# A change to a kernel

A Trainium2 kernel in raw Bass. Each change is traced through the code before it is run; then its result is given, and at the end why.

## The inputs

From the reference program:

~~~python
D_MODEL = 1024
BATCH = 1
SEQ = 128
DEPTH = 2
DEC_BATCH = 1
DEC_SEQ = 512
PAST_LEN = 128
GRID_W = 64
EPS = 1e-6
HG_HEADS = 4
HG_DK = 64
HG_DV = 64
HG_QK = HG_HEADS * HG_DK
HG_VW = HG_HEADS * HG_DV
HG_CHUNK = 64
MLA_HEADS = 8
MLA_Q_LORA = 256
MLA_KV_LORA = 128
MLA_NOPE = 64
MLA_ROPE = 32
MLA_V = 64
MLA_SCALE = (MLA_NOPE + MLA_ROPE) ** -0.5
MLA_QBLOCK = 128
ROPE_THETA = 10000.0
RW_HEADS = 4
RW_N = 64
RW_W = RW_HEADS * RW_N
RW_DECAY_LORA = 64
RW_AAA_LORA = 64
RW_GATE_LORA = 128
RW_LN_EPS = 64e-5
D_MIX = HG_VW + MLA_HEADS * MLA_V + RW_W
HG_COLS = 3 * HG_QK + 2 * HG_VW
MLA_COLS = MLA_Q_LORA + MLA_KV_LORA + MLA_ROPE
RW_COLS = 3 * RW_W + 2 * RW_DECAY_LORA + 2 * RW_AAA_LORA + RW_GATE_LORA
IN_COLS = HG_COLS + MLA_COLS + RW_COLS
D_FF = 2816
N_EXPERTS = 8
TOP_K = 2
D_FF_EXPERT = 1024
N_DENSE = (DEPTH + 1) // 2
N_MOE = DEPTH // 2
kernel_name = 'hybrid_hgrn2_mla_rwkv7_diffusion_step'
~~~

The reference program's inputs, by name, type and shape:

~~~text
x_prompt: float32 [1, 128, 1024]
x_sample: float32 [1, 512, 1024]
c: float32 [1, 1024]
cache_mla_ckv: float32 [1, 2, 128, 128]
cache_mla_kpe: float32 [1, 2, 128, 32]
state_hgrn: float32 [1, 2, 2, 4, 64, 64]
state_rwkv: float32 [1, 2, 2, 4, 64, 64]
c_ctx: float32 [1024]
w_mod: float32 [2, 1024, 6144]
b_mod: float32 [2, 6144]
norm_w: float32 [2, 4, 1024]
w_in: float32 [2, 1024, 2848]
w_out: float32 [2, 1024, 1024]
hgrn_lb: float32 [2, 2, 256]
hgrn_gnorm: float32 [2, 256]
mla_q_norm: float32 [2, 256]
mla_w_uq: float32 [2, 256, 768]
mla_kv_norm: float32 [2, 128]
mla_w_ukv: float32 [2, 128, 1024]
rwkv_mu: float32 [2, 2, 1152]
rwkv_w0: float32 [2, 2, 256]
rwkv_w2: float32 [2, 2, 64, 256]
rwkv_a0: float32 [2, 2, 256]
rwkv_a2: float32 [2, 2, 64, 256]
rwkv_g2: float32 [2, 128, 256]
rwkv_k_k: float32 [2, 256]
rwkv_k_a: float32 [2, 256]
rwkv_r_k: float32 [2, 4, 64]
rwkv_ln_w: float32 [2, 256]
rwkv_ln_b: float32 [2, 256]
ffn_w1: float32 [1, 1024, 2816]
ffn_w3: float32 [1, 1024, 2816]
ffn_w2: float32 [1, 2816, 1024]
moe_router: float32 [1, 1024, 8]
moe_router_b: float32 [1, 8]
moe_w1: float32 [1, 8, 1024, 1024]
moe_w3: float32 [1, 8, 1024, 1024]
moe_w2: float32 [1, 8, 1024, 1024]
~~~

## The kernel

This version passes the check below. Parts that the changes do not touch are left out, as marked.

~~~python
from contextlib import ExitStack
import numpy as np
import concourse.bass as bass
from concourse import mybir
F32 = mybir.dt.float32
F32R = mybir.dt.float32r
U32 = mybir.dt.uint32
I32 = mybir.dt.int32
ALU = mybir.AluOpType
ACT = mybir.ActivationFunctionType
AX = mybir.AxisListType
P = 128
D = 1024
KD = D // P
SEQ, LAT, PAST = 128, 512, 128
T = SEQ + LAT
NT = T // P
HALF = T // 2
GROUPS = ((0, SEQ), (SEQ, T))
DEPTH = 2
# ... lines 21 to 26 left out
FF = 2816
KF = FF // P
NE = 8
# ... lines 30 to 33 left out
RING = 4
PAIR = 2 * KD * P
MOD_PAIRS = 6 * D // P // 2
IN_TILES = 20
IN_PAIRS = IN_TILES // 2 + 2
OUT_PAIRS = D // P // 2
UP_PAIRS = KF
DOWN_PAIRS = KF * KD // 16
EXP_UP, EXP_DOWN = D // P, D // P // 2
FFN_PAIRS = [UP_PAIRS + DOWN_PAIRS, NE * (EXP_UP + EXP_DOWN)]
BLOCKS = (2 * T - NE) // P + NE
# ... lines 45 to 48 left out
    return b * UP_GROUPS + max(b - 1, 0) * DOWN_GROUPS + i
def down_group(b, i):
    return min(b + 2, BLOCKS) * UP_GROUPS + b * DOWN_GROUPS + i
GROUP_ORDER = sorted([(up_group(b, i), b, 2 * i) for b in range(BLOCKS) for i in range(UP_GROUPS)]
                     + [(down_group(b, i), b, EXP_UP + 2 * i) for b in range(BLOCKS) for i in range(DOWN_GROUPS)])
STAGES = [("mod", 0, MOD_PAIRS), ("in", 0, IN_PAIRS), ("mod", 1, MOD_PAIRS), ("out", 0, OUT_PAIRS), ("ffn", 0, FFN_PAIRS[0]),
          ("in", 1, IN_PAIRS), ("out", 1, OUT_PAIRS), ("ffn", 1, FFN_PAIRS[1])]
# ... lines 56 to 62 stand in the diff
PJ_KPE, PJ_KPR, PJ_HV = 36, 37, 38
SQUARES = (F0, 24, F0, H0)
HG_QB, HG_QF, HG_KF, HG_KB, HG_ATT, HG_S = 2, 4, 6, 8, 10, 14
HG_T, HG_K0, HG_MASK, HG_TOK = (40, 42), 44, 46, (50, 52)
HG_GROUPS = ((0, 3), (3, NT))
# ... lines 68 to 73 stand in the diff
C_LEV = 3 * P
C_STR = C_LEV + 14 * P
C_INC = C_STR + 2 * P
C_COS = C_INC + 2 * P
C_SIN = C_COS + LAT
C_RANK = C_SIN + LAT
# ... lines 80 to 82 left out
V_LBL = V_BMOD + 48
# ... lines 84 to 99 left out
W_CKV = W_G2 + 256
# ... lines 101 to 104 left out
NW = W_RT + KD * NE
# ... lines 106 to 114 left out
EVENTS = {
    **{n: 16 for n in ("sw_in", "hg_out", "ckv_out", "kpe_out", "rw_out")},
# ... lines 117 to 134 left out
    **{n: 0 for n in ("rt_mm", "rt_x", "rt_e", "rt_g", "rt_t", "rt_tf", "rt_b", "rt_bf", "rt_hi", "rt_lo", "rt_lm", "rt_lf", "ff_hi", "ff_lo")},
    "ff_g": KF,
}
STEPS = {
    "hg_dve": ("pj_d", "hg_osq", "hg_ms"), "hg_act": ("pj_a", "hg_rt", "hg_sg"), "hg_pe": ("hv_mm", "hg_om"),
    "ml_dve": ("ml_sq", "ml_ms", "ml_rc", "ml_c", "ml_kp"), "ml_pe": ("ml_ss", "ml_bc"),
    "rw_dve": ("rw_sh", "rw_sq", "rw_ms", "rw_b", "rw_bf", "rw_ysq", "rw_vs", "rw_done"),
# ... lines 142 to 147 left out
def build(nc, stream, const_d, vec_d, sw_d, x_d, c_d, y_d, ckv_d, kpe_d, hg_d, rw_d):
    with ExitStack() as ctx:
# ... lines 150 to 152 left out
        ring = sb("ring", RING * PAIR)
        x = sb("x", KD * T)
        work_at = nc.sbuf_base
        W = sb("work", SLOTS * T)
        sw_at = nc.sbuf_base
        sw = sb("sw", NW)
        const = sb("const", NC_)
        vec = sb("vec", DEPTH * NV)
        cs = sb("cs", 2 * KD)
        modv = sb("modv", 96)
        lbt = sb("lbt", 24)
        place = sb("place", 24)
        wend = sb("wend", 20)
# ... lines 166 to 173 stand in the diff
        HR = nc.alloc_sbuf_tensor_at("hi_r", [P, HIS * PAIR], F32R, offset=work_at + B_HI * 4)
        ps = ctx.enter_context(nc.psum_tensor("ps", [P, 8, 512], F32))
        xs_d = nc.dram_tensor("moe_x", [BLOCKS * P, D], F32, kind="Internal").ap()
        ys_d = nc.dram_tensor("moe_y", [BLOCKS * P, D], F32, kind="Internal").ap()
        sems = {}
        def S(name, j=0):
            name = STEP_OF[name][0] if name in STEP_OF else name
            if (name, j) not in sems:
                sems[name, j] = ctx.enter_context(nc.semaphore(f"{name}_{j}" if j else name))
            return sems[name, j]
        def at(name, l, n):
            if name in STEP_OF:
                return l * STEP_OF[name][2] + STEP_OF[name][1] + n
            return l * EVENTS.get(name, 1) + n
        pair_in = [S("pair_in", j) for j in range(RING)]
        pair_used = S("pair_used")
        acc_done = [S("acc_done", u) for u in range(2)]
        acc_free = [S("acc_free", u) for u in range(2)]
        w_hi = [S("w_hi", u) for u in range(2)]
        w_lo = [S("w_lo", u) for u in range(2)]
# ... lines 194 to 196 left out
            g = (3 * d + RW_SETS.index(pair)) * 5 + lev
            return g if l == 0 and g < MOD_PAIRS else -1
        def slot(i, n=1):
            return W[:, i * T:(i + n) * T]
        def slot_r(i):
            return WR[i // KD][:, i % KD * T:(i % KD + 1) * T]
# ... lines 203 to 208 stand in the diff
        def raw_lo(n, count=1):
            i, j = divmod(n % RAW, RING)
            return RR[i][:, j * PAIR:(j + count) * PAIR]
        def w_high(n, count=1):
            return HR[:, n % HIS * PAIR:(n % HIS + count) * PAIR]
        def moving(ap, k):
            return ap.rearrange("p (u k f) -> p u k f", u=4, k=KD)[:, :, k, :]
        x_hi, x_low, g_hi, g_low = (SR[:, i * KD * P:(i + 1) * KD * P] for i in range(4))
        def block_x(b):
            return W[:, B_X + b % 2 * D:B_X + (b % 2 + 1) * D]
        def block_y(b):
            return W[:, B_Y + b % 2 * D:B_Y + (b % 2 + 1) * D]
        block_g, block_a = W[:, B_G:B_G + D], W[:, B_A:B_A + D]
        small = W[:, 49 * T:50 * T]
        place_i = small[:, 0:2 * NT].bitcast(I32)
        owner_i = small[0:1, 16:16 + BLOCKS].bitcast(I32)
# ... lines 225 to 230 left out
        def ml_scores(n):
            return ps[:, 2 * (n % 2):2 * (n % 2) + 2, 0:HALF]
        ml_turned, ml_out, ml_feat = ps[:, 4:6, :], ps[:, 6, 0:VD + 1], ps[:, 7, :].rearrange("p (g t) -> p g t", g=4)
        def halves(ap):
            return ap.rearrange("p (a b) -> p a b", a=2)
# ... lines 236 to 239 left out
        def acc(u):
            return ps[:, 2 * u:2 * u + 2, 0:HALF]
        factor = wend[:]
        ident, ones, blk = C(C_ID), C(C_ONE), C(C_BLK)
# ... lines 244 to 247 left out
        acc0 = [sum(ACC_LAYER[:l]) for l in range(DEPTH)]
        split0 = [sum(SPLIT_LAYER[:l]) for l in range(DEPTH)]
        block = ctx.enter_context(nc.Block())
        @block.sync
        def _(sp):
            def load(j, n):
                sp.dma_start(ring[:, j * PAIR:(j + 1) * PAIR], stream[n]).then_inc(pair_in[j], 16)
# ... lines 255 to 257 left out
            with sp.Fori(0, groups) as i:
                for j in range(RING):
                    sp.wait_ge(pair_used, i * RING + (j + 1))
                    load(j, i * RING + (RING + j))
            for n in range(RING + groups * RING, PAIRS):
                sp.wait_ge(pair_used, n - RING + 1)
# ... lines 264 to 291 left out
        def _(pool):
            for l in range(DEPTH):
# ... lines 294 to 297 left out
                if l == 0:
# ... lines 299 to 302 left out
                    for b in range(BLOCKS):
                        nc.gpsimd.dma_start(xs_d[b * P:(b + 1) * P, :], zero).then_inc(S("xs_zero"), 16)
            at_ = bass.IndirectOffsetOnAxis
            pool.wait_ge(S("xs_zero"), 16 * BLOCKS)
            pool.wait_ge(S("rt_slot"), at("rt_slot", 0, 1))
            for c in range(NT):
                pool.wait_ge(S("tok_ok"), c + 1)
                for i in range(2):
                    col = i * NT + c
                    nc.gpsimd.indirect_dma_start(xs_d, at_(ap=place_i[:, col:col + 1], axis=0),
                                                 W[:, B_TOK + c * D:B_TOK + (c + 1) * D], None).then_inc(S("xs_out"), 16)
            pool.wait_ge(S("ys_out", 0), (BLOCKS + 1) // 2 * 16)
            pool.wait_ge(S("ys_out", 1), BLOCKS // 2 * 16)
# ... lines 316 to 322 left out
        def _(pe):
            mm = nc.tensor.matmul
            def take(n, groups=0):
                pe.wait_ge(pair_in[n % RING], groups * 16 + 16 * (n // RING + 1))
            def pair_is_used(bank=7):
                mm(ps[:, bank, 508:510], ident, cs[:, 0:2], start=True, stop=True).then_inc(pair_used, 1)
            def product(u, s, outs, stat, mov, more=0, ready=None):
                pe.wait_ge(w_hi[u], more + (s + 1))
                hi, lo = part(u, 0), part(u, 1)
                for k in range(KD):
                    if ready is not None:
                        pe.wait_ge(ready[0], ready[1] + (k + 1))
                    for x_ in range(2):
                        for i, out in enumerate(outs):
                            mm(out, stat(hi, k), mov(x_, k, i), start=(k == 0 and x_ == 0), stop=False)
                pe.wait_ge(w_lo[u], more + (s + 1))
                for k in range(KD):
                    for i, out in enumerate(outs):
                        last = mm(out, stat(lo, k), mov(0, k, i), start=False, stop=(k == KD - 1))
                return last
            def gemm_pair(a, s, x_hi, x_lo, more=0, ready=None):
                for u in range(2):
                    pe.wait_ge(acc_free[u], more + a) if a else None
                    product(u, s, [ps[:, 2 * u + hf, 0:HALF] for hf in range(2)],
                            lambda w, k: w[:, k * P:(k + 1) * P],
                            lambda lo, k, hf: slot_r((x_hi, x_lo)[lo] + k)[:, hf * HALF:(hf + 1) * HALF],
                            more, ready if u == 0 else None).then_inc(acc_done[u], 1)
                pair_is_used()
            def mod_products(n, bank, ks, groups=0):
                for k in ks:
                    if k == 0:
                        take(n, groups)
                    base = (n % RING) * PAIR + k * 256
                    last = mm(ps[0:2, bank, 0:256], cs[:, 2 * k:2 * k + 2], ring[:, base:base + 256],
# ... lines 357 to 359 left out
            def mod_turn(bank, row):
                for j in range(2):
                    last = pe.transpose(ps[:, bank, 256 + 2 * j:258 + 2 * j], row[:, j * P:(j + 1) * P], ident[0:2, 0:2])
                last.then_inc(S("mod_col"), 1)
            def modulation():
                pe.wait_ge(S("cs_ok"), 1)
                pe.wait_ge(S("const_in"), 16)
                def turn(i, j):
                    pe.wait_ge(S("mod_cp"), i * RING + (j + 1))
                    pair_is_used(4 + j)
                    mod_turn(4 + j, mod_row)
                with pe.Fori(0, MOD_PAIRS // RING) as i:
                    for j in range(RING):
                        pe.wait_ge(S("mod_out"), i * RING + (j - 1)) if j > 1 else None
                        mod_products(j, 4 + j, range(KD // 2), groups=i)
                        if j:
                            turn(i, j - 1)
                        mod_products(j, 4 + j, range(KD // 2, KD), groups=i)
                    turn(i, RING - 1)
            def norm_sums(l, w):
                src = SQUARES[w]
                for k in range(KD):
                    pe.wait_ge(S("n_sq"), at("n_sq", l, w * KD + k + 1))
                    for hf in range(2):
                        last = mm(ps[:, 4 + hf, 0:HALF], ones, slot(src + k)[:, hf * HALF:(hf + 1) * HALF],
                                  start=(k == 0), stop=(k == KD - 1))
                last.then_inc(S("n_sum"), 1)
            def spread(rows, bank, first, step):
                for c in range(NT):
                    stat = factor[:, first + step * c:first + step * c + 1].to_broadcast([P, rows.stop - rows.start])
                    for a, b in ((2 * P, HALF), (HALF, 3 * P)) if c == 2 else ((c * P, (c + 1) * P),):
                        hf, col = divmod(a, HALF)
                        last = mm(ps[rows, bank + hf, col:col + b - a], stat, ident[:, a - c * P:b - c * P],
                                  start=True, stop=True)
                return last
            def head_sums(src0, sig, n, l):
# ... lines 396 to 406 left out
            def projection(l):
                a0, s0 = acc0[l], split0[l]
                for t in range(IN_TILES // 2):
                    gemm_pair(a0 + t, s0 + t, X_HI, H0, ready=(S("n_lo"), at("n_lo", l, 0)) if t == 0 else None)
                t = IN_TILES // 2
                gemm_pair(a0 + t, s0 + t, X_HI, H0)
                s_ = s0 + t + 1
                for u in range(2):
                    pe.wait_ge(w_hi[u], s_ + 1)
                    pe.wait_ge(w_lo[u], s_ + 1)
                for c in range(NT):
                    for k in range(KD):
                        u, j = divmod(k, KD // 2)
                        for w_, x_ in ((0, X_HI), (0, H0), (1, X_HI)):
                            last = mm(ps[:, 4 + c // 2, (c % 2) * 256:(c % 2) * 256 + 256],
                                      slot_r(x_ + k)[:, c * P:(c + 1) * P],
                                      part(u, w_)[:, j * 256:(j + 1) * 256],
                                      start=(k == 0 and w_ == 0 and x_ == X_HI), stop=(k == KD - 1 and w_ == 1))
                last.then_inc(S("hv_mm"), 1)
                pair_is_used()
            def transposes(src0, bank0, sig):
                for i in range(2 * NT):
                    c, p = divmod(i, 2)
                    last = pe.transpose(ps[:, bank0 + i // 4, (i % 4) * P:(i % 4 + 1) * P],
                                        slot(src0 + p)[:, c * P:(c + 1) * P], ident)
# ... lines 432 to 499 left out
            def mla(l):
                pe.wait_ge(S("sw_in"), at("sw_in", l, 16))
# ... lines 502 to 539 left out
                for c in range(6):
                    if c >= 4:
                        pe.wait_ge(S("ml_vf"), at("ml_vf", l, c - 3))
                    src = sw[:, W_CKV:W_CKV + PAST] if c == 5 else slot(PJ_CKV)[:, c * P:(c + 1) * P]
# ... lines 544 to 593 left out
            def rwkv(l):
# ... lines 595 to 622 left out
                for d in range(2):
# ... lines 624 to 747 left out
                    for c in range(NT):
# ... lines 749 to 755 left out
                        for h in range(HEADS):
                            p, e = divmod(h, 2)
# ... lines 758 to 770 left out
            def out_projection(l):
                for t in range(OUT_PAIRS):
                    gemm_pair(acc0[l] + IN_TILES // 2 + 1 + t, split0[l] + IN_PAIRS + t, O_HI, H0,
                              ready=(S("o_lo"), at("o_lo", l, 0)) if t == 0 else None)
            def dense_ffn(l):
                n0 = FIRST["ffn", l]
                a0 = acc0[l] + IN_TILES // 2 + 1 + OUT_PAIRS
                s0 = split0[l] + IN_PAIRS + OUT_PAIRS
                groups = UP_PAIRS // RING
                with pe.Fori(0, groups) as i:
                    for j in range(RING):
                        gemm_pair(a0 + j, s0 + j, X_HI, H0, more=i * RING,
                                  ready=(S("n_lo"), at("n_lo", l, KD)) if j == 0 else None)
                for j in range(groups * RING, UP_PAIRS):
# ... lines 785 to 808 stand in the diff
                for k in range(KD):
                    pe.wait_ge(S("n_lo"), at("n_lo", 1, KD + k + 1))
                    for w_, x_ in ((0, MOE_X_HI), (0, MOE_X_LO), (1, MOE_X_HI)):
                        for hf in range(2):
                            last = mm(ps[0:NE, 4 + hf, 0:HALF], rt[w_][:, k * NE:(k + 1) * NE],
                                      slot_r(x_ + k)[:, hf * HALF:(hf + 1) * HALF],
                                      start=(k == 0 and w_ == 0 and x_ == MOE_X_HI), stop=(k == KD - 1 and w_ == 1))
                last.then_inc(S("rt_lm"), 1)
                def tokens(c):
                    if c >= 2:
                        pe.wait_ge(S("tok_ok"), c - 1)
                    for k in range(KD):
                        last = pe.transpose(ps[:, 2 * (c % 2) + k // 4, (k % 4) * P:(k % 4 + 1) * P],
                                            slot(H0 + k)[:, c * P:(c + 1) * P], ident)
# ... lines 823 to 825 left out
                for c in range(NT):
                    last = pe.transpose(ps[:, 6, c * NE:(c + 1) * NE], slot(53)[0:NE, c * P:(c + 1) * P],
                                        ident[0:NE, 0:NE])
# ... lines 829 to 836 left out
                for c in range(NT):
                    for a in range(c + 1, NT):
                        mm(ps[:, 7, a * NE:(a + 1) * NE], ones, chunk(c), start=False, stop=(c == NT - 2))
                for c in range(NT):
                    last = mm(ps[:, 7, 64:64 + NE], ones, chunk(c), start=(c == 0), stop=(c == NT - 1))
                last.then_inc(S("rt_rank"), 1)
            def moe():
                def turn_x(b):
# ... lines 845 to 848 left out
                    for k in range(KD):
                        last = pe.transpose(ps[:, 6 + k // 4, (k % 4) * P:(k % 4 + 1) * P],
                                            block_x(b)[:, k * P:(k + 1) * P], ident)
                    last.then_inc(S("x_turn"), 1)
                def turn_g(b):
                    pe.wait_ge(S("x_hi"), min(b + 2, BLOCKS))
                    pe.wait_ge(S("x_lo"), min(b + 2, BLOCKS))
# ... lines 856 to 886 left out
                for b in range(BLOCKS):
                    up(b)
                    if b + 1 < BLOCKS:
# ... lines 890 to 893 left out
                down(BLOCKS - 1)
            def moe_out():
                for c in range(NT):
# ... lines 897 to 899 left out
                    for k in range(KD):
                        last = pe.transpose(ps[:, 2 * (c % 2) + k // 4, (k % 4) * P:(k % 4 + 1) * P],
                                            W[:, B_Y0 + c * D + k * P:B_Y0 + c * D + (k + 1) * P], ident)
                    last.then_inc(S("f_turn"), 1)
            for l in range(DEPTH):
                if l == 0:
                    modulation()
                norm_sums(l, 0)
                projection(l)
                hgrn(l)
                mla(l)
                rwkv(l)
                out_projection(l)
                norm_sums(l, 1)
                norm_sums(l, 2)
                if l == 0:
                    dense_ffn(l)
                    norm_sums(l, 3)
                else:
                    router()
                    moe()
                    moe_out()
        @block.scalar
        def _(sc):
            act = nc.scalar.activation
            def copy(dst, src):
                return act(dst, src, ACT.Copy)
            def square(k, w):
                s = slot(F0 + k) if w % 2 else x[:, k * T:(k + 1) * T]
                act(slot(SQUARES[w] + k), s, ACT.Square).then_inc(S("n_sq"), 1)
            def evict(t, a, w):
                sc.wait_ge(acc_done[0], a + t + 1)
                copy(halves(slot(F0 + 2 * t)), acc(0)).then_inc(acc_free[0], 1)
                if t:
                    sc.wait_ge(acc_free[0], a + t)
                    square(2 * t - 2, w)
                    sc.wait_ge(acc_free[1], a + t)
                    square(2 * t - 1, w)
            def x_part(k, w, l):
                sc.wait_ge(S("n_mod"), at("n_mod", l, w // 2 * KD + k + 1))
                hi = MOE_X_HI if w == 2 and l % 2 else X_HI
                copy(slot_r(hi + k), slot(H0 + k)).then_inc(S("n_hi"), 1)
            def split_pair(n, a, s, groups=0, more=0):
                sc.wait_ge(pair_in[n % RING], groups * 16 + 16 * (n // RING + 1))
                for u in range(2):
# ... lines 945 to 950 stand in the diff
                    sc.wait_ge(S("x_in"), 16)
                elif w % 2:
                    end = acc0[l] + (IN_TILES // 2 + 1 + OUT_PAIRS if w == 1 else ACC_LAYER[l])
                    sc.wait_ge(acc_free[0], end)
                    sc.wait_ge(acc_free[1], end)
                for k in range(0 if pre else KD - 2, KD):
                    if w == 2:
                        sc.wait_ge(S("n_x"), at("n_x", l, k + 1))
                    elif w == 0 and l:
                        sc.wait_ge(S("n_x"), at("n_x", l - 1, KD + k + 1))
                    square(k, w)
                sc.wait_ge(S("n_ms"), at("n_ms", l, w + 1))
                act(slot(53), slot(53), ACT.Sqrt).then_inc(S("n_rt"), 1)
                if pre:
                    if w == 0:
# ... lines 966 to 977 left out
            def projection(l):
                a0 = acc0[l]
                n0, s0 = FIRST["in", l], split0[l]
                for t in range(IN_TILES // 2):
                    split_pair(n0 + t, a0 + t, s0 + t)
                    sc.wait_ge(acc_done[0], a0 + t + 1)
                    copy(halves(slot(16 + 2 * t)), acc(0)).then_inc(acc_free[0], 1)
                for t in range(IN_TILES // 2, IN_PAIRS):
                    split_pair(n0 + t, a0 + t, s0 + t)
                sc.wait_ge(acc_done[0], a0 + IN_TILES // 2 + 1)
                copy(halves(slot(PJ_KPE))[64:96], acc(0)[64:96]).then_inc(acc_free[0], 1)
                sc.wait_ge(S("hv_mm"), at("hv_mm", l, 1))
                copy(slot(PJ_HV, 2)[:, 0:1024].rearrange("p (a b) -> p a b", a=2), ps[:, 4:6, :])
                copy(slot(PJ_HV, 2)[:, 1024:1280], ps[:, 6, 0:256]).then_inc(S("pj_a"), 1)
            def hgrn(l):
# ... lines 993 to 998 left out
                for d in range(2):
                    sc.wait_ge(S("hg_tr"), at("hg_tr", l, d + 1))
                    copy(slot(HG_TOK[d], 2)[:, 0:1024].rearrange("p (a b) -> p a b", a=2), ps[:, 3 * d:3 * d + 2, :])
                    copy(slot(HG_TOK[d], 2)[:, 1024:1280], ps[:, 3 * d + 2, 0:256]).then_inc(S("hg_kt"), 1)
# ... lines 1003 to 1005 left out
            def mla(l):
# ... lines 1007 to 1015 left out
                for h in range(MH):
# ... lines 1017 to 1019 left out
                    copy(ml_q[0:QK, h, 0:SEQ], ps[0:QK, 2 * u + 1, 0:SEQ]).then_inc(S("ml_qa"), 1)
# ... lines 1021 to 1035 left out
                def features(j):
                    sc.wait_ge(S("ml_ft"), at("ml_ft", l, j + 1))
                    copy(tiles(2, 4)[:, :, j * P:(j + 1) * P], ml_feat).then_inc(S("ml_ff"), 1)
                exponent(0)
                for n in range(MH * NT):
# ... lines 1041 to 1046 left out
                    if n < MH:
                        copy(out[:, 0:P], ml_turned[:, 0, 0:P]).then_inc(S("ml_pt"), 1)
                    else:
                        copy(out[:, 0:512], ml_turned[:, 0])
                        copy(out[:, 512:640], ml_turned[:, 1, 0:P]).then_inc(S("ml_pt"), 1)
# ... lines 1052 to 1054 left out
            def rwkv(l):
# ... lines 1056 to 1071 left out
                for d in range(2):
# ... lines 1073 to 1090 left out
                    for pair in RW_SETS:
                        for c in pair:
# ... lines 1093 to 1095 left out
                            copy(slot(51)[:, 256 * (c % 2):256 * (c % 2) + 256], ps[:, 6, 256:512]).then_inc(S("rw_atf"), 1)
                        for lev in range(5):
                            g = mod_group(l, d, pair, lev)
                            if g >= 0:
                                mod_rows(7, MOD_PAIRS + g)
                                sc.wait_ge(S("mod_col"), MOD_PAIRS + g + 1)
                                copy(mod_raw[:, 4 * g:4 * g + 4], ps[:, 7, 256:260]).then_inc(S("mod_out"), 1)
                        for c in pair:
                            sc.wait_ge(S("rw_gt"), at("rw_gt", l, NT * d + c + 1))
                            copy(akv[:, c], ps[:, 6, 0:256])
                            copy(gt[:, c], ps[:, 6, 256:512]).then_inc(S("rw_gtf"), 1)
                sc.wait_ge(S("rw_vs"), at("rw_vs", l, 1))
                act(factor, factor, ACT.Sqrt).then_inc(S("rw_rs"), 1)
            def moe():
                def turned(b):
                    sc.wait_ge(S("x_turn"), b + 1)
                    copy(x_hi, ps[:, 6:8, :].rearrange("p a b -> p (a b)")).then_inc(S("x_hi"), 1)
                def high(g):
# ... lines 1114 to 1116 left out
                    for i in range(2):
                        n = 2 * g + i
                        copy(w_high(n), raw(n)).then_inc(S("e_hi"), 1)
# ... lines 1120 to 1125 left out
                def out(b, i):
                    sc.wait_ge(S("e_used"), down_group(b, i) + 1)
                    if b >= 2 and i == 0:
                        sc.wait_ge(S("ys_out", b % 2), 16 * (b // 2))
                    copy(block_y(b)[:, i * 512:(i + 1) * 512], ps[:, 4 + i, :]).then_inc(S("e_y"), 1)
# ... lines 1131 to 1133 left out
                def g_turned(b):
                    sc.wait_ge(S("g_turn"), b + 1)
                    copy(g_hi, ps[:, 6:8, :].rearrange("p a b -> p (a b)")).then_inc(S("gt_hi"), 1)
# ... lines 1137 to 1139 left out
                for b in range(BLOCKS):
# ... lines 1141 to 1149 left out
                    for i in range(2):
                        high(up_group(b + 1, i) if b + 1 < BLOCKS else down_group(b, i))
# ... lines 1152 to 1156 left out
                for i in range(2):
                    out(BLOCKS - 1, i)
                store(BLOCKS - 1)
                junk = W[:, B_G:B_G + D]
                for c in range(NT):
                    sc.wait_ge(S("f_sum"), c + 1)
                    act(junk, W[:, B_Y0 + c * D:B_Y0 + (c + 1) * D], ACT.Square, accum_out=st8[:, c:c + 1]).then_inc(S("f_sq"), 1)
                    sc.wait_ge(S("f_ms"), c + 1)
                    act(st8[:, c:c + 1], st8[:, c:c + 1], ACT.Sqrt).then_inc(S("f_rt"), 1)
            def mod_rows(bank, g, more=0):
                sc.wait_ge(S("mod_row"), more + (g + 1))
                copy(mod_row, ps[0:2, bank, 0:256]).then_inc(S("mod_cp"), 1)
            for l in range(DEPTH):
                if l == 0:
                    sc.dma_start(cs[:], c_d).then_inc(S("c_in"), 16)
# ... lines 1172 to 1174 left out
                    sc.dma_start(sw[:], sw_d[0]).then_inc(S("sw_in"), 16)
                    sc.wait_ge(S("c_in"), 16)
                    act(cs[:], cs[:], ACT.Silu).then_inc(S("cs_ok"), 1)
# ... lines 1178 to 1180 left out
                    with sc.Fori(0, MOD_PAIRS // RING) as i:
                        for j in range(RING):
                            mod_rows(4 + j, j, i * RING)
                            sc.wait_ge(S("mod_col"), i * RING + (j + 1))
                            copy(W[:, bass.ds(i * (4 * RING) + (48 * T + 512 + 4 * j), 4)], ps[:, 4 + j, 256:260]
                                 ).then_inc(S("mod_out"), 1)
                norm(l, 0)
                projection(l)
                hgrn(l)
                sc.wait_ge(S("hg_fin"), at("hg_fin", l, 2))
                sc.dma_start(hg_d[l], fin[:]).then_inc(S("hg_out"), 16)
                mla(l)
# ... lines 1193 to 1201 stand in the diff
                    split_pair(FIRST["out", l] + t, a + t, s0 + t)
                    if t == 0:
                        for k in range(KD):
                            copy(slot_r(O_HI + k), slot(H0 + k)).then_inc(S("o_hi"), 1)
                    evict(t, a, 1)
                sc.drain()
                norm(l, 1)
                norm(l, 2)
                a = acc0[l] + IN_TILES // 2 + 1 + OUT_PAIRS
                n0, s0 = FIRST["ffn", l], split0[l] + IN_PAIRS + OUT_PAIRS
                if l % 2 == 0:
                    for j in range(UP_PAIRS):
                        split_pair(n0 + j, a + j, s0 + j)
                        sc.wait_ge(acc_done[0], a + j + 1)
# ... lines 1216 to 1224 stand in the diff
                        sc.wait_ge(S("tok_t"), c + 1)
                        copy(W[:, B_TOK + c * D:B_TOK + (c + 1) * D].rearrange("p (a b) -> p a b", a=2),
                             ps[:, 2 * (c % 2):2 * (c % 2) + 2, :]).then_inc(S("tok_ok"), 1)
                    sc.wait_ge(S("rt_x"), at("rt_x", 0, 1))
                    s5 = slot(51)[:, 3 * NT:4 * NT]
                    act(s5, s5, ACT.Exp).then_inc(S("rt_e"), 1)
                    moe()
# ... lines 1232 to 1237 stand in the diff
            tt, ts, stt, cp = v.tensor_tensor, v.tensor_scalar, v.scalar_tensor_tensor, v.tensor_copy
            def done(name, l=0):
                ve.drain()
                ve.sem_inc(S(name), 1)
            def setup():
                ve.wait_ge(S("vec_in"), 16)
                lo, hi = V(0, V_LBL, 4), V(0, V_LBL + 4, 4)
                tt(lbt[:, 16:20], lo, hi, ALU.max)
                ve.drain()
                tt(lbt[:, 0:4], lo, lbt[:, 16:20], ALU.subtract)
                tt(lbt[:, 4:8], hi, lbt[:, 16:20], ALU.subtract).then_inc(S("lb_x"), 1)
# ... lines 1249 to 1271 left out
                done("mod_ok", l)
            def split_pair(n, s, more=0):
                for u in range(2):
                    split_tile(n, s, u, more)
            def split_tile(n, s, u, more=0):
                ve.wait_ge(w_hi[u], more + (s + 1))
# ... lines 1278 to 1283 stand in the diff
                ve.wait_ge(S("n_sum"), at("n_sum", l, w + 1))
                ts(halves(slot(53)), ps[:, 4:6, 0:HALF], 1.0 / D, EPS, ALU.mult, ALU.add).then_inc(S("n_ms"), 1)
                ve.wait_ge(S("n_rt"), at("n_rt", l, w + 1))
                v.reciprocal(slot(53), slot(53))
                ve.drain()
                if w % 2 == 0:
                    for k in range(KD):
                        tt(slot(XRAW + k), x[:, k * T:(k + 1) * T], slot(53), ALU.mult).then_inc(S("n_h"), 1)
                    hi, lo = (MOE_X_HI, MOE_X_LO) if w == 2 and l % 2 else (X_HI, H0)
                    for k in range(KD):
                        ve.wait_ge(S("n_hi"), at("n_hi", l, w // 2 * KD + k + 1))
                        x_lo(k, hi, "n_lo", lo)
                    return
                tt(slot(F0), slot(F0), slot(53), ALU.mult)
                for k in range(KD):
                    ve.drain()
                    if k + 1 < KD:
                        tt(slot(F0 + k + 1), slot(F0 + k + 1), slot(53), ALU.mult)
                    for g, (a, b) in enumerate(GROUPS):
                        col = 2 * ((2 if w == 1 else 5) * KD + k) + g
                        xs = x[:, k * T + a:k * T + b]
                        last = stt(xs, slot(F0 + k)[:, a:b], modv[:, col:col + 1], xs, ALU.mult, ALU.add)
                    last.then_inc(S("n_x"), 1)
            def projection(l):
                a0 = acc0[l]
                n0, s0 = FIRST["in", l], split0[l]
                for t in range(IN_TILES // 2):
                    split_pair(n0 + t, s0 + t)
                    ve.wait_ge(acc_done[1], a0 + t + 1)
                    cp(halves(slot(17 + 2 * t)), acc(1)).then_inc(acc_free[1], 1)
                for t in range(IN_TILES // 2, IN_PAIRS):
                    split_pair(n0 + t, s0 + t)
                ve.wait_ge(acc_done[1], a0 + IN_TILES // 2 + 1)
                cp(halves(slot(PJ_KPR))[64:96], acc(1)[64:96]).then_inc(acc_free[1], 1)
                done("pj_d", l)
                ve.wait_ge(S("pj_a"), at("pj_a", l, 1))
            def head_rsqrt(dst, scale, add, op, ms, rt, n, l):
# ... lines 1321 to 1324 left out
                for p in range(2):
                    last = tt(halves(slot(dst + p)), halves(slot(dst + p)), ps[:, 4 + 2 * p:6 + 2 * p, 0:HALF], ALU.mult)
                return last
            def hgrn(l):
# ... lines 1329 to 1335 left out
                if l:
                    ve.wait_ge(S("xs_zero"), 16 * BLOCKS)
# ... lines 1338 to 1379 left out
                for step in range(8):
                    for c in range(NT):
                        n = NT * step + c
                        ve.wait_ge(S("hg_s"), at("hg_s", l, n + 1))
                        src = ps[:, 2 * (n % 3):2 * (n % 3) + 2, 0:256].rearrange("p e (s t) -> p e s t", s=2)
# ... lines 1385 to 1421 left out
            def mla(l):
# ... lines 1423 to 1426 left out
                raw, part, tmp = (slot(s)[64:96] for s in (PJ_KPE, PJ_KPR, 22))
# ... lines 1428 to 1445 left out
                stt(halves(slot(PJ_CKV)), halves(slot(PJ_CKV)), V(l, V_KVN), ps[:, 6:8, 0:HALF], ALU.mult, ALU.mult).then_inc(S("ml_c"), 1)
# ... lines 1447 to 1459 left out
                for c in range(6):
                    ve.wait_ge(S("ml_v"), at("ml_v", l, c + 1))
                    cp(ml_v[:, c, :, 0:VD], ps[:, c % 4, :].rearrange("p (h v) -> p h v", h=MH)).then_inc(S("ml_vf"), 1)
# ... lines 1463 to 1488 left out
            def rwkv(l):
# ... lines 1490 to 1528 left out
                for d in range(2):
# ... lines 1530 to 1541 left out
                    tt(slot(14, 2), slot(10, 2), slot(8, 2), ALU.subtract).then_inc(S("rw_bb"), 1)
# ... lines 1543 to 1564 left out
                    for pair in RW_SETS:
                        for c in pair:
# ... lines 1567 to 1582 left out
                            tt(uu[:, c], uu[:, c], heads_bc(ident), ALU.add).then_inc(S("rw_lm"), 1)
# ... lines 1584 to 1643 left out
                    for c in range(NT):
# ... lines 1645 to 1647 left out
                        for e in range(2):
                            r_ = slice(64 * e, 64 * e + 64)
                            src = ps[r_, 4 + 2 * (c % 2) + e, 0:256].rearrange("p (s t) -> p s t", s=2)
# ... lines 1651 to 1670 left out
            def gates(l):
# ... lines 1672 to 1681 left out
                tt(rt[1], sw[:, W_RT:W_RT + KD * NE], rt[0].bitcast(F32), ALU.subtract).then_inc(S("rt_lo"), 1)
                ve.wait_ge(S("rt_lm"), at("rt_lm", 0, 1))
                cp(halves(slot(53))[0:NE], ps[0:NE, 4:6, 0:HALF]).then_inc(S("rt_lf"), 1)
# ... lines 1685 to 1703 left out
                tt(s5(3), s5(1), s5(0), ALU.subtract).then_inc(S("rt_x"), 1)
# ... lines 1705 to 1727 left out
                cp(place_i, where).then_inc(S("rt_slot"), 1)
# ... lines 1729 to 1735 left out
                cp(owner_i, owner).then_inc(S("rt_owner"), 1)
# ... lines 1737 to 1742 left out
            def moe():
                def turned(b):
                    ve.wait_ge(S("x_hi"), b + 1)
                    tt(x_low, ps[:, 6:8, :].rearrange("p a b -> p (a b)"), x_hi.bitcast(F32), ALU.subtract).then_inc(S("x_lo"), 1)
                def low(g):
                    for i in range(2):
                        n = 2 * g + i
                        ve.wait_ge(S("e_hi"), n + 1)
                        tt(raw_lo(n), raw(n), w_high(n).bitcast(F32), ALU.subtract).then_inc(S("e_lo"), 1)
# ... lines 1752 to 1758 left out
                def g_turned(b):
                    ve.wait_ge(S("gt_hi"), b + 1)
                    tt(g_low, ps[:, 6:8, :].rearrange("p a b -> p (a b)"), g_hi.bitcast(F32), ALU.subtract).then_inc(S("gt_lo"), 1)
# ... lines 1762 to 1777 left out
            def moe_out():
# ... lines 1779 to 1786 left out
                def scaled(c):
                    f, ms = W[:, B_Y0 + c * D:B_Y0 + (c + 1) * D], st8[:, c:c + 1]
                    ve.wait_ge(S("f_sq"), c + 1)
                    ts(ms, ms, 1.0 / D, EPS, ALU.mult, ALU.add).then_inc(S("f_ms"), 1)
# ... lines 1791 to 1811 left out
            for l in range(DEPTH):
# ... lines 1813 to 1815 left out
                ve.wait_ge(S("sw_in"), at("sw_in", l, 16))
# ... lines 1817 to 1819 left out
                a, s0 = acc0[l] + IN_TILES // 2 + 1, split0[l] + IN_PAIRS
                for t in range(OUT_PAIRS):
                    if t == 0:
                        split_tile(FIRST["out", l], s0, 0)
# ... lines 1824 to 1826 left out
                        split_tile(FIRST["out", l], s0, 1)
                    else:
                        split_pair(FIRST["out", l] + t, s0 + t)
                    ve.wait_ge(acc_done[1], a + t + 1)
                    cp(halves(slot(F0 + 2 * t + 1)), acc(1)).then_inc(acc_free[1], 1)
                ve.wait_ge(acc_free[0], a + OUT_PAIRS)
# ... lines 1833 to 1835 left out
                a = acc0[l] + IN_TILES // 2 + 1 + OUT_PAIRS
                n0, s0 = FIRST["ffn", l], split0[l] + IN_PAIRS + OUT_PAIRS
                if l % 2 == 0:
                    for j in range(UP_PAIRS):
                        split_pair(n0 + j, s0 + j)
                        ve.wait_ge(acc_done[1], a + j + 1)
                        ve.wait_ge(acc_free[0], a + j + 1)
# ... lines 1843 to 1852 stand in the diff
                    gates(l)
                    moe()
                    moe_out()
                    continue
                norm(l, 3)
def _stat(w):
    k, m = w.shape
    return w.reshape(k // P, P, m // P, P).transpose(2, 1, 0, 3)
def _pairs(t):
    n = t.shape[0]
    return t.reshape(n // 2, 2, P, KD * P).transpose(0, 2, 1, 3).reshape(n // 2, P, PAIR)
def _constants():
# ... lines 1865 to 1879 left out
    for r in range(ROPE):
        axis, j = divmod(r, half)
# ... lines 1882 to 1887 left out
def layout(inp):
# ... lines 1889 to 1892 left out
    rows = lambda w: w.reshape(KD, P, -1, 256).transpose(2, 1, 0, 3).reshape(-1, P, PAIR)
# ... lines 1894 to 1968 left out
~~~

## The check

Each version is built for the chip and then run in the instruction-level simulator with its race detector on. The run must end, and the outputs must be finite and agree with the reference within bounds. A version can fail by a data race, a semaphore race, a deadlock, NaN or inf, wrong values, a read of memory that it has not written, or a refusal by the build. The simulator fills memory that was never written with NaN and refuses most reads of bytes that still belong to an earlier tile.

## Change 1, to the kernel above

~~~diff
--- before.py
+++ after.py
@@ -56,7 +56,7 @@
 FIRST = {(s, l): sum(n for _, _, n in STAGES[:i]) for i, (s, l, _) in enumerate(STAGES)}
 PAIRS = sum(n for _, _, n in STAGES) - FFN_PAIRS[1]
 ACC_LAYER = [IN_TILES // 2 + 1 + OUT_PAIRS + UP_PAIRS + OUT_PAIRS, IN_TILES // 2 + 1 + OUT_PAIRS]
-SPLIT_LAYER = [IN_PAIRS + OUT_PAIRS + UP_PAIRS, IN_PAIRS + OUT_PAIRS]
+SPLIT_LAYER = [IN_PAIRS + OUT_PAIRS + UP_PAIRS + DOWN_PAIRS, IN_PAIRS + OUT_PAIRS]
 SLOTS = 54
 H0, F0 = 0, 8
 PJ_Q, PJ_F, PJ_G, PJ_CQ, PJ_CKV, PJ_RW = 16, (18, 20), 22, 24, 26, 27
@@ -68,6 +68,10 @@
 XRAW = 16
 X_HI, O_HI, MOE_X_HI, MOE_X_LO = 8, 16, 24, 32
 SPLIT = 40
+DOWN_PARTS = KF * KD // 8
+G_EARLY = 12
+G_SLOTS = (47, 49, 50, 51, 52, 53)
+DOWN_END = [(KF * (o + 1) - 1) // 8 for o in range(KD)]
 B_Y, B_RAW, B_G, B_A, B_HI, B_X, B_TOK = 0, 8 * T, 13312, 14336, 24 * T, 24 * T + HIS * PAIR, 40 * T
 B_Y0, B_Y1 = 8 * T, 24 * T
 C_ID, C_ONE, C_BLK = 0, P, 2 * P
@@ -166,8 +170,8 @@
         st8 = sb("st8", 16)
         ka1 = sb("ka1", 2)
         fin = sb("fin", 256)
-        WR = [nc.alloc_sbuf_tensor_at(f"work_r{i}", [P, KD * T], F32R, offset=work_at + i * KD * T * 4)
-              for i in range(SPLIT // KD + 1)]
+        WR = [nc.alloc_sbuf_tensor_at(f"work_r{i}", [P, min(KD, SLOTS - i * KD) * T], F32R, offset=work_at + i * KD * T * 4)
+              for i in range(SPLIT // KD + 2)]
         SR = nc.alloc_sbuf_tensor_at("sw_r", [P, 4 * KD * P], F32R, offset=sw_at)
         RR = [nc.alloc_sbuf_tensor_at(f"raw_r{i}", [P, RING * PAIR], F32R, offset=o)
               for i, o in enumerate((ring_at, work_at + B_RAW * 4))]
@@ -203,6 +207,12 @@
         def part(u, lo):
             a = (2 * u + lo) * KD * P
             return WR[SPLIT // KD][:, a:a + KD * P]
+        def g_high(k):
+            if k < 6:
+                return slot_r(G_SLOTS[k])
+            if k < G_EARLY:
+                return SR[:, (k - 6) * T:(k - 5) * T]
+            return slot_r(k + 26 if k < 14 else k - 14)
         def raw(n):
             j = n % RAW
             return ring[:, j * PAIR:(j + 1) * PAIR] if j < RING else W[:, B_RAW + (j - RING) * PAIR:B_RAW + (j - RING + 1) * PAIR]
@@ -785,24 +795,36 @@
                     gemm_pair(a0 + j, s0 + j, X_HI, H0)
                 n0 += UP_PAIRS
                 a0 += UP_PAIRS
-                pe.wait_ge(S("ff_g"), at("ff_g", l, KF))
-                for o in range(D // P):
-                    u, a = o % 2, a0 + o // 2
-                    pe.wait_ge(acc_free[u], a)
-                    for k in range(KF):
-                        sub = o * KF + k
-                        n = n0 + sub // 16
-                        if sub % 16 == 0:
-                            take(n)
-                        base = (n % RING) * PAIR + (sub % 16) * P
+                s0 += UP_PAIRS
+                def out(o, hf):
+                    return ps[:, 2 * (o % 2) + hf, 0:HALF]
+                def g_half(k, x_, hf):
+                    return (g_high(k), slot_r(16 + k))[x_][:, hf * HALF:(hf + 1) * HALF]
+                for i in range(DOWN_PARTS):
+                    u = i % 2
+                    pe.wait_ge(w_hi[u], s0 + i // 2 + 1)
+                    hi, lo = part(u, 0), part(u, 1)
+                    for j in range(8):
+                        o, k = divmod(8 * i + j, KF)
+                        if o == 0:
+                            pe.wait_ge(S("ff_lo"), k + 1)
+                        if k == 0:
+                            pe.wait_ge(acc_free[o % 2], a0 + o // 2)
+                        for x_ in range(2):
+                            for hf in range(2):
+                                mm(out(o, hf), hi[:, j * P:(j + 1) * P], g_half(k, x_, hf),
+                                   start=(k == 0 and x_ == 0), stop=False)
+                    pe.wait_ge(w_lo[u], s0 + i // 2 + 1)
+                    for j in range(8):
+                        o, k = divmod(8 * i + j, KF)
                         for hf in range(2):
-                            last = mm(ps[:, 2 * u + hf, 0:HALF], ring[:, base:base + P],
-                                      slot(16 + k)[:, hf * HALF:(hf + 1) * HALF],
-                                      start=(k == 0), stop=(k == KF - 1))
+                            last = mm(out(o, hf), lo[:, j * P:(j + 1) * P], g_half(k, 0, hf),
+                                      start=False, stop=(k == KF - 1))
                         if k == KF - 1:
-                            last.then_inc(acc_done[u], 1)
-                        if sub % 16 == 15:
-                            pair_is_used()
+                            last.then_inc(acc_done[o % 2], 1)
+                    mm(ps[:, 7, 504:506], ident, cs[:, 0:2], start=True, stop=True).then_inc(S("dn_used"), 1)
+                    if u:
+                        pair_is_used()
             def router():
                 rt = [SR[:, i * KD * NE:(i + 1) * KD * NE] for i in range(2)]
                 pe.wait_ge(S("rt_lo"), at("rt_lo", 0, 1))
@@ -945,6 +967,11 @@
                     sc.wait_ge(acc_done[u], more + a) if a else None
                     base = (n % RING) * PAIR + u * KD * P
                     copy(part(u, 0), ring[:, base:base + KD * P]).then_inc(w_hi[u], 1)
+            def g_split(k):
+                if k == 0:
+                    sc.wait_ge(S("xs_zero"), 16 * BLOCKS)
+                sc.wait_ge(S("ff_g"), k + 1 if k < G_EARLY else KF)
+                copy(g_high(k), slot(16 + k)).then_inc(S("ff_hi"), 1)
             def norm(l, w):
                 pre = w % 2 == 0
                 if l == 0 and w == 0:
@@ -1193,9 +1220,6 @@
                 rwkv(l)
                 sc.wait_ge(S("rw_fin"), at("rw_fin", l, 2))
                 sc.dma_start(rw_d[l], fin[:]).then_inc(S("rw_out"), 16)
-                if l + 1 < DEPTH:
-                    sc.wait_ge(S("rw_done"), at("rw_done", l, 1))
-                    sc.dma_start(sw[:], sw_d[l + 1]).then_inc(S("sw_in"), 16)
                 a, s0 = acc0[l] + IN_TILES // 2 + 1, split0[l] + IN_PAIRS
                 sc.wait_ge(S("rw_done"), at("rw_done", l, 1))
                 for t in range(OUT_PAIRS):
@@ -1216,9 +1240,25 @@
                         if j >= 2:
                             sc.wait_ge(S("ff_g"), at("ff_g", l, j - 1))
                         act(halves(slot(38 + j % 2)), acc(0), ACT.Silu).then_inc(acc_free[0], 1)
+                        if 0 < j <= G_EARLY:
+                            g_split(j - 1)
                     a += UP_PAIRS
-                    for t in range(OUT_PAIRS):
-                        evict(t, a, 3)
+                    n0, s0 = n0 + UP_PAIRS, s0 + UP_PAIRS
+                    for i in range(DOWN_PARTS):
+                        n, u = n0 + i // 2, i % 2
+                        sc.wait_ge(pair_in[n % RING], 16 * (n // RING + 1))
+                        if i < 2:
+                            sc.wait_ge(acc_done[u], a)
+                        else:
+                            sc.wait_ge(S("dn_used"), i - 1)
+                        base = (n % RING) * PAIR + u * KD * P
+                        copy(part(u, 0), ring[:, base:base + KD * P]).then_inc(w_hi[u], 1)
+                        if i == 1:
+                            for k in range(G_EARLY, KF):
+                                g_split(k)
+                        for o in range(0, KD, 2):
+                            if DOWN_END[o] == i - 2:
+                                evict(o // 2, a, 3)
                 else:
                     copy(SR[:, 0:KD * NE], sw[:, W_RT:W_RT + KD * NE]).then_inc(S("rt_hi"), 1)
                     for c in range(NT):
@@ -1232,6 +1272,7 @@
                     continue
                 sc.drain()
                 norm(l, 3)
+                sc.dma_start(sw[:], sw_d[l + 1]).then_inc(S("sw_in"), 16)
         @block.vector
         def _(ve):
             v = nc.vector
@@ -1278,6 +1319,9 @@
                 base = (n % RING) * PAIR + u * KD * P
                 tt(part(u, 1), ring[:, base:base + KD * P], part(u, 0).bitcast(F32), ALU.subtract
                    ).then_inc(w_lo[u], 1)
+            def ff_low(k):
+                ve.wait_ge(S("ff_hi"), k + 1)
+                tt(slot_r(16 + k), slot(16 + k), g_high(k).bitcast(F32), ALU.subtract).then_inc(S("ff_lo"), 1)
             def x_lo(k, x_hi, sig, lo=H0):
                 tt(slot_r(lo + k), slot(H0 + k), slot_r(x_hi + k).bitcast(F32), ALU.subtract).then_inc(S(sig), 1)
             def norm(l, w):
@@ -1843,10 +1887,19 @@
                         tt(halves(slot(16 + j)), halves(slot(38 + j % 2)), acc(1), ALU.mult
                            ).then_inc(acc_free[1], 1)
                         done("ff_g", l)
+                        if 1 < j <= G_EARLY + 1:
+                            ff_low(j - 2)
                     a += UP_PAIRS
-                    for t in range(OUT_PAIRS):
-                        ve.wait_ge(acc_done[1], a + t + 1)
-                        cp(halves(slot(F0 + 2 * t + 1)), acc(1)).then_inc(acc_free[1], 1)
+                    n0, s0 = n0 + UP_PAIRS, s0 + UP_PAIRS
+                    for i in range(DOWN_PARTS):
+                        split_tile(n0 + i // 2, s0 + i // 2, i % 2)
+                        if i == 1:
+                            for k in range(G_EARLY, KF):
+                                ff_low(k)
+                        for o in range(1, KD, 2):
+                            if DOWN_END[o] == i - 2 or i == DOWN_PARTS - 1 and DOWN_END[o] > i - 2:
+                                ve.wait_ge(acc_done[1], a + o // 2 + 1)
+                                cp(halves(slot(F0 + o)), acc(1)).then_inc(acc_free[1], 1)
                     ve.wait_ge(acc_free[0], a + OUT_PAIRS)
                     ve.drain()
                 else:
~~~

### Trace

1. The diff, hunk by hunk.
 - `SPLIT_LAYER[0]` gains `DOWN_PAIRS`, so the `w_hi`/`w_lo` counts of layer 1 start 11 later.
 - New constants: `DOWN_PARTS`, `G_EARLY`, `G_SLOTS`, `DOWN_END`.
 - `WR` gets a seventh F32R view, over slots 48 to 53.
 - New `g_high(k)`: places for the high halves in work slots and in `SR` (memory of `sw`).
 - PE: the down product becomes three-term over split weights, in PSUM banks 0 to 3, with new waits `ff_lo` and `w_hi`/`w_lo`, a new `dn_used`, and a tiny matmul in bank 7.
 - ACT: new `g_split` signalling `ff_hi`; the early `sw` load is removed; a down loop copies weights and calls `evict`; the `sw` load moves after `norm(l, 3)`.
 - DVE: new `ff_low` writes low halves in place in slots 16 to 37 and signals `ff_lo`; the down loop splits weights and evicts odd tiles.

2. Counts. `KF` = 22, so `DOWN_PAIRS` = 22*8//16 = 11 and `DOWN_PARTS` = 22. `DOWN_END` is [2, 5, 8, 10, 13, 16, 19, 21]. Each part holds 8 stationary tiles of 128 columns, 1024 in all, which is one half of a `PAIR`. Up and down together perform 33 splits, matching the new `SPLIT_LAYER` term. This closes.

3. Views. `range(SPLIT // KD + 2)` is 0 to 6. View 5 has min(8, 14) = 8 slots, and view 6 has min(8, 6) = 6. `slot_r(47)` is the last slot of view 5 and `slot_r(53)` the last of view 6. `part` uses 4*1024 = 4096 columns from slot 40, which is 6.4 slots, so slot 47 is clear of it. `SR` is 4096 wide, and six halves of 640 need 3840. All fit; no new memory is claimed, since these are aliases.

4. Map of `g_high`. k = 0..5 take slots 47, 49, 50, 51, 52, 53. k = 6..11 take `sw`. k = 12, 13 take slots 38, 39. k = 14..21 give `slot_r(k - 14)`, slots 0..7, which are also `H0`. Low halves stay in slots 16..37, and outputs go to `F0` = slots 8..15.

5. Do early halves deadlock? At ACT trip j, after Silu, `g_split(j - 1)` waits for `ff_g` at j, made by DVE trip j-1. At DVE trip j, `ff_low(j - 2)` waits for `ff_hi` at j-1, made at ACT trip j-1. At j = 12 ACT does k = 11; at j = 13 DVE does it. Every wait points backward, so there is no cycle here.

6. Do late halves hurt the up product? ACT at i = 0 and 1 waits `acc_done[u]` at `a`, so by i = 1 the PE has finished all up products and slots 0..7 (their low inputs) are free. k = 12, 13 overwrite the Silu buffers after `ff_g` at KF, which follows DVE's last read of them. This closes for the writes at i = 1.

7. Is `sw` free for k = 6? ACT has already waited `rw_done` before the out projection, and `xs_zero` is awaited in `g_split(0)`. The reload of `sw` follows `norm(l, 3)`, whose wait on `n_ms` descends from `n_sum`, issued by the PE after its down products. It closes on the printed lines.

8. Down loop, first trips. PE part 0 waits `w_hi[0]`, then `ff_lo` 1..8. Part 1 needs `ff_lo` up to 16, made by DVE at i = 1 after `split_tile`, which needs only `w_hi[1]`. ACT publishes that before its late `g_split` calls. At i = 2 ACT waits `dn_used` at 1, which the PE makes after part 0. So part buffers are reused only after their reader, two parts back, has finished. The ring slot is released by `pair_is_used()` after the PE waited for both `w_lo` halves, so DVE has read it.

9. PSUM. Tile o = 0 runs to part 2, and o = 1 starts there in banks 2, 3. Tile o = 2 returns to banks 0, 1 at part 5 (index 44) and waits `acc_free[0]`; ACT evicts o = 0 at i = 4. Tile o = 3 starts at part 8, and DVE evicts o = 1 at i = 7. The last odd tile, o = 7, ends at part 21 and is caught by `i == DOWN_PARTS - 1`. Tile o = 6 is evicted at i = 21. Progress holds.

10. What else does `evict` do? For t > 0 it calls `square(2 * t - 2, w)` and `square(2 * t - 1, w)`. The call is `evict(o // 2, a, 3)`, and `square` writes `act(slot(SQUARES[w] + k), s, ACT.Square)`. With `SQUARES = (F0, 24, F0, H0)`, w = 3 gives H0, so squares 0 and 1 land in slots 0 and 1. Step 4 puts `g_high(14)` and `g_high(15)` there. Are those still needed?

11. t = 1 is o = 2, `DOWN_END[2]` = 8, so it runs at i = 10. Before it, ACT waited `dn_used` at 9 (part 8 finished), copied part 10 and raised `w_hi[0]`. In `evict` it waits `acc_done[0]` for o = 2, reached in part 8, then its own `acc_free[0]`; then it writes slot 0. The wait on `acc_free[1]` at a+1 comes before `square(1)` and is met by DVE's eviction of o = 1. None of these waits covers part 9 or later.

12. PE part 10 covers indices 80..87, which is o = 3, k = 14..21. With x_ = 0 it reads `g_high(14)` in slot 0 and `g_high(15)` in slot 1, and reads them again in the low-weight pass. Its release is `w_hi[0]` for part 10, which ACT raised before the square. So the PE's read of slot 0 and ACT's write of slot 0 have no semaphore between them, in either direction.

13. Does it matter if the PE wins? For o = 4, k = 14 is index 102, part 12. Its `w_hi` comes from ACT at i = 12, after the squares at i = 10, so the PE then multiplies by F0 squared instead of the high half. Squares 2..5 at i = 15 and 21 damage `g_high(16)` to `g_high(19)` the same way. In the old loop the PE read only slots 16..37 here, so slots 0..7 were idle.

14. Remaining operands. `ff_low` reads a slot and writes the same bytes through an F32R view, elementwise with equal extents and unit steps, after ACT's copy raised `ff_hi`. ACT copies write SBUF. DVE writes slot 53 for `norm(l, 3)` only after `n_sum`, when the PE no longer reads `g_high(5)`. No other fault appears.

15. Weighing. The overlap of `g_high(14..19)` with the w = 3 squares is certain by address. The unordered pair, ACT square at i = 10 against PE part 10, is met first and exists on every schedule; wrong values follow from part 12 even if the race went kindly. With the race detector on, the forecast is a data race on slot 0 of the work buffer.

Verdict before the run: it fails with a data race (chance of passing: 3 in 100).

### Result

The version failed with a data race.

~~~text
RaceCondition: Single-core race (core 0)
READ(work_r0_49) without proper synchronization with prior op WRITE(work) which is Activation instruction #572, but this READ is only synchronized with Activation instructions through #570.
Prior Instruction I-18054 : ACT Activation wait:S[acc_free]>=38 out=[dt.float32@work_set:[[34560, 128], [1, 640]]] in=[dt.float32@work_set+5120:[[34560, 128], [1, 640]], 0, 1, 0] func=ActivationFunctionType.Square  update:S[n_sq]++1
Current Instruction I-8229 :  PE Matmult wait:S[w_hi]>=44 out=[dt.float32@ps_set+1024:[[4096, 128], [1, 320]]] in=[dt.float32r@work_r0_49_set:[[5120, 128], [1, 320]], dt.float32r@work_r5_54_set:[[5120, 128], [1, 128]]] start_tensor_calc=False stop_tensor_calc=False tile_size=(128, 128) tile_position=(0, 0) 
~~~

## Trying a fix

Steps 10 to 12 found this: the `Square` behind `acc_free` >= 38 (37 + 1) writes slot 0, and the matmul behind `w_hi` >= 44 (38 + 5 + 1) reads `g_high(14)` there. All w = 3 squares must follow the last down product; `norm` already waits for that.

~~~diff
--- before.py
+++ after.py
@@ -953,5 +953,5 @@
                 sc.wait_ge(acc_done[0], a + t + 1)
                 copy(halves(slot(F0 + 2 * t)), acc(0)).then_inc(acc_free[0], 1)
-                if t:
+                if t and w != 3:
                     sc.wait_ge(acc_free[0], a + t)
                     square(2 * t - 2, w)
@@ -981,5 +981,5 @@
                     sc.wait_ge(acc_free[0], end)
                     sc.wait_ge(acc_free[1], end)
-                for k in range(0 if pre else KD - 2, KD):
+                for k in range(0 if pre or w == 3 else KD - 2, KD):
                     if w == 2:
                         sc.wait_ge(S("n_x"), at("n_x", l, k + 1))
~~~

In `norm(0, 3)` both `acc_free` waits reach 41, so tile 7 is finished and evicted before any square writes slots 0 to 7. The eight squares keep their order and the `n_sq` count, and `evict` loses only waits that guarded squares. No new memory is used. What remains is a fault later in the run that the race hid, for instance around the moved `sw` load or in left-out lines; that weighs little. Chance of passing: 88 in 100.

The patched version passed the check.

The pass confirms that nothing else on the simulated path fails; the patched version was not run on a chip. The patch cures the fault: in `norm(0, 3)` every square now follows tile 7. It gives up the overlap of squares 0 to 5 with the down product. "All w = 3 squares must follow the last down product" holds only while their destination, `H0`, also holds live high halves; moving either the squares or those halves is the other place to mend, with room that left-out lines decide. The two hunks were run only together.

## Why change 1 failed

The rule comes from the code: memory may be overwritten only after its last reader, and `SQUARES[3]` is `H0`, whose slots keep live high halves until part 21, the last part. Before the change the down product never read `H0`, so early squares needed no wait for the rest of that product.

A chip would be harmed: at part 12 the PE reads slot 0 again, after ACT's later `w_hi`, and multiplies by a square.

The trace in hindsight. The forecast was right, and steps 10 to 12 decided it. Recounted: `DOWN_END`, indices 80..87 for part 10, index 102 in part 12, and the trips i = 15 and 21 of squares 2..5 all hold. Step 13 says too much of squares 4 and 5: at their trip, i = 21, only part 21 still has to read `g_high(18)` and `g_high(19)`, and its `w_hi` is raised before them, so they race with that part but spoil nothing if the PE wins. The result settles the race; the wrong values of step 13 were not run. The patched version ran to its end with the counts of steps 8 and 9 and the moved `sw` load of step 7 unchanged, which bears those steps out. No deciding step rested on left-out lines.

To carry over. When a change parks live operands in slots that were idle, list every later writer of those slots, including helpers such as `evict` that write through a table like `SQUARES`, and check each against the last read of the parked data.
